# A change to a kernel

A Trainium2 kernel in raw Bass. Each change is traced through the code before it is run; then its result is given, and at the end why.

## The inputs

From the reference program:

~~~python
D_MODEL = 1024
BATCH = 1
SEQ = 512
DEPTH = 1
D_MIX = D_MODEL
ATTN_HEAD_DIM = 64
ATTN_HEADS = (D_MIX // 2) // ATTN_HEAD_DIM
ATTN_KV_HEADS = 2
ATTN_WIDTH = ATTN_HEADS * ATTN_HEAD_DIM
ATTN_KV_WIDTH = ATTN_KV_HEADS * ATTN_HEAD_DIM
WINDOW = 128
BLOCK = 128
ROPE_THETA = 10000.0
GLA_HEADS = 4
GLA_WIDTH = D_MIX - ATTN_WIDTH
GLA_DV = GLA_WIDTH // GLA_HEADS
GLA_DK = GLA_DV // 2
GLA_QK_WIDTH = GLA_HEADS * GLA_DK
GLA_GATE_RANK = 16
GLA_GATE_TAU = 16.0
GLA_CHUNK = 64
D_FF = 2816
PLE_DIM = 256
EPS = 1e-6
IN_SIZES = (ATTN_WIDTH, ATTN_KV_WIDTH, ATTN_KV_WIDTH,
            GLA_QK_WIDTH, GLA_QK_WIDTH, GLA_WIDTH, GLA_GATE_RANK, GLA_WIDTH)
D_IN = sum(IN_SIZES)
DEPTH_2 = 2
CHUNK = 64
Q_BLOCK = 128
ROPE_THETA_2 = 500000.0
ROPE_FRACTION = 4
NORM_EPS = 1e-6
N_MIXERS = 2
DIFF_HEAD_DIM = 64
DIFF_HEADS = D_MODEL // (2 * DIFF_HEAD_DIM)
DIFF_V_DIM = 2 * DIFF_HEAD_DIM
DSA_HEAD_DIM = 64
DSA_HEADS = D_MODEL // DSA_HEAD_DIM
DSA_Q_RANK = D_MODEL // 4
def setup_inputs(seed=0):
    out = dict(first_inputs(seed))
    for name, value in second_inputs(seed + 1).items():
        if name != "x":
            out[name + "_2"] = value
    return out
def setup_inputs(seed=0):
    import zlib
    import numpy as np
    out = dict(_drawn_inputs(seed))
    spreads = {}
    factors = {'q_norm': 7.131,
     'k_norm': 6.378,
     'attn_sinks': 7.237,
     'gla_b_gate': 2.745,
     'ple_gate_norm': 4.716,
     'norm_mix_2': 2.681,
     'norm_mlp_2': 2.733,
     'diff_q_norm_2': 5.074,
     'diff_k_norm_2': 5.011,
     'diff_lam_k1_2': 6.801,
     'diff_subln_2': 4.07,
     'dsa_cq_norm_2': 7.723,
     'dsa_q_norm_2': 8.0,
     'dsa_k_norm_2': 8.0}
    for name, (base, spread) in spreads.items():
        noise = np.random.default_rng([zlib.crc32(name.encode()), seed]).standard_normal(out[name].shape)
        drawn = base * np.exp(spread * noise) if base else spread * noise
        out[name] = __import__('jax').numpy.asarray(drawn.astype(out[name].dtype))
    for name, factor in factors.items():
        out[name] = (out[name] * factor).astype(out[name].dtype)
    return out
~~~

## The kernel

This version passes the check below. Parts that the changes do not touch are left out, as marked.

~~~python
from contextlib import ExitStack
import math
import numpy as np
import concourse.bass as bass
from concourse import mybir
F32 = mybir.dt.float32
F32R = mybir.dt.float32r
BF16 = mybir.dt.bfloat16
I32 = mybir.dt.int32
U8 = mybir.dt.uint8
ALU = mybir.AluOpType
ACT = mybir.ActivationFunctionType
AX = mybir.AxisListType
P = 128
D = 1024
S = 512
KT = D // P
NT = S // P
# ... lines 19 to 31 left out
G_FFN1, G_MIX, G_FFN2, G_PLEG, G_PLE, G_MIX0, G_MLP0, G_MIX1, G_MLP1 = range(0, 72, 8)
G_QN, G_KN, G_GLA, G_DQ, G_DK, G_SUB, G_SQ, G_SK, G_CQ, G_BG, G_LQ, G_LK, G_SINK = (
    72, 73, 74, 75, 76, 77, 78, 79, 80, 82, 84, 85, 86)
G_ROWS = 87
# ... lines 36 to 94 left out
def program(nc, io, out):
# ... lines 96 to 98 left out
    with ctx:
        def sb(name, shape, dt=F32):
            return ctx.enter_context(nc.sbuf_tensor(name, shape, dt))
        sems = {}
        def sem(name):
            if name not in sems:
                sems[name] = ctx.enter_context(nc.semaphore(name))
            return sems[name]
        x_res = sb("x_res", [P, KT, S])
# ... lines 108 to 120 left out
        free_x = alias("free_x", [P, 2 * KT, S], F32, 0)
# ... lines 122 to 127 left out
        buf_a = sb("buf_a", [P, 2, S])
        buf_b = sb("buf_b", [P, 2, S])
        buf_c = sb("buf_c", [P, 2, S])
# ... lines 131 to 136 left out
        gains = sb("gains", [P, G_ROWS])
        gcol = sb("gcol", [P, 8])
        ident = sb("ident", [P, P])
# ... lines 140 to 145 left out
        mean = sb("mean", [P, P])
        eps = sb("eps", [P, 1])
        one = sb("one", [P, 1])
        sm = sb("sm", [P, 96])
        psum = ctx.enter_context(nc.psum_tensor("psum", [P, 8, S], F32))
        bank = [psum[:, i, :] for i in range(8)]
        TILES = {"gq": 5, "gla": 4, "dq": 16, "sub": 8, "cq": 2, "kx": 1, "qi": 4, "sq": 16}
        ROPE, SPLIT, NORM = ("gq", "dq", "kx", "qi", "sq"), ("gla", "sub", "cq"), tuple(t for t in TILES if t != "qi")
        def use(name, kind, v=0):
            if name in ("a2", "a3"):
                per = {"_oc": KT, "_hi": 0}.get(kind, KT * NT)
                return sem("pairs" + kind), v + (per if name == "a3" else 0)
            users = (NORM if kind in ("_sq", "_msq", "_bc", "_nrm", "_rms", "_rs") else
                     ROPE if kind in ("_rot", "_sin", "_cos") else
                     SPLIT if kind == "_hi" else ("gla",) if kind == "_pre" else tuple(TILES))
            each = (lambda n: 1) if kind in ("_rms", "_rs") else TILES.get
            return sem("norm" + kind), v + sum(each(n) for n in users[:users.index(name)])
# ... lines 163 to 171 left out
        def hi(e, c, j=0):
            if c >= NB:
                return
            e.wait_ge(sem(f"landed{c % 2}"), 16 * j + 16 * (c // 2 + 1))
            if c >= 2:
                e.wait_ge(sem("pe_blk"), 2 * j + (c - 1))
            e.activation(w_hi[:, c % 2, :], w_raw[:, c % 2, :], ACT.Copy).then_inc(sem("hi_done"), 1)
        def lo(e, c, j=0):
            if c >= NB:
                return
            e.wait_ge(sem("hi_done"), 2 * j + (c + 1))
            e.tensor_tensor(w_lo[:, c % 2, :], w_raw[:, c % 2, :], w_hi[:, c % 2, :].bitcast(F32),
                            ALU.subtract).then_inc(sem("lo_done"), 1)
# ... lines 185 to 188 left out
        def _(sp):
# ... lines 190 to 201 left out
            sp.dma_start(ident[:], io["c_ident"]).then_inc(sem("const_a"), 16)
# ... lines 203 to 309 left out
        emb = arena[:, 1536:5632].rearrange("p (k t) -> p k t", t=S)
        sig = arena[:, 5632:9728].rearrange("p (k t) -> p k t", t=S)
# ... lines 312 to 346 left out
        def _(pe):
            def mm(out, lhsT, rhs, start=True, stop=True):
                return pe.matmul(out, lhsT, rhs, start=start, stop=stop)
# ... lines 350 to 353 left out
            def begin(c, j=0):
                wait_lo(pe, c, j)
                if c >= 2 or not isinstance(j, int):
                    pe.wait_ge(sem("evac"), 2 * j + (c - 1))
# ... lines 358 to 413 left out
            def gn_apply(name, rope):
                tiles = GN[name]["tiles"]
                def rotate(i):
# ... lines 417 to 419 left out
                    mm(bank[4 + i % 2], rot[:, rope, :], buf_a[:, i % 2, :]).then_inc(use(name, "_rot")[0], 1)
                pe.wait_ge(*use(name, "_rs", 1))
                for i, (z, o, grp, idx, g) in enumerate(tiles):
                    if i >= 2:
                        pe.wait_ge(*use(name, "_nrm", i - 1))
                    mm(bank[6 + i % 2], spread[:, idx * P:(idx + 1) * P], rs16[grp]).then_inc(use(name, "_bc")[0], 1)
# ... lines 426 to 431 left out
            pe.transpose(bank[7][:, 0:G_ROWS], buf_d[0:G_ROWS, 0, 0:P], ident[0:G_ROWS, 0:G_ROWS]).then_inc(sem("gains_t"), 1)
            pe.wait_ge(sem("x_in"), 16 * NT)
            for k in range(KT):
                if k >= 3:
                    pe.wait_ge(sem("x_copied"), k - 2)
                for n in range(NT):
                    last = pe.transpose(bank[4 + k % 3][:, n * P:(n + 1) * P],
                                        arena[:, n * D + k * P:n * D + (k + 1) * P], ident[:])
                last.then_inc(sem("x_tr"), 1)
            def setup():
                pe.wait_ge(sem("const_c"), 48)
                mm(bank[7], mean[0:1, :], arena[0:1, 1024:1536]).then_inc(sem("pos_mm"), 1)
                pe.wait_ge(sem("lam_prod"), 1)
                mm(bank[6][:, 0:1], arena[:, 2048:2176], sm[:, 64:65])
                mm(bank[6][:, 1:2], arena[:, 2176:2304], sm[:, 64:65])
                mm(bank[6][:, 8:16], mean[0:8, :], sm[0:8, 66:74]).then_inc(sem("lam_mm"), 1)
# ... lines 448 to 463 left out
            pe.wait_ge(sem("evac"), c + 8)
            pe.wait_ge(sem("mix_const"), 32)
            for m in range(2):
                mm(bank[6 + m], wgu[:, m * P:(m + 1) * P], glr).then_inc(sem("gate_mm"), 1)
# ... lines 468 to 470 left out
            pe.wait_ge(sem("evac"), c + 10)
            pe.wait_ge(*use("gq", "_out", 5))
            pe.wait_ge(sem("kswap"), 32)
            def a1_scores(h):
                half, kv = h % 2, h // 4
                hs = slice(HD * half, HD * half + HD)
                keys = ak if half == kv else ak_swap
                if h >= 2:
                    pe.wait_ge(sem("a1_exp"), h - 1)
                for n in range(NT):
                    dst = bank[2 * (h % 2) + n // 2][:, (n % 2) * 256:(n % 2 + 1) * 256]
                    mm(dst, ident_bf[:], first_mask if n == 0 else band_mask, True, False)
                    q = aq[hs, h // 2, n * P:(n + 1) * P]
                    if n == 0:
                        last = mm(dst[:, P:], q, keys[hs, 0:P], False, True)
                    else:
# ... lines 487 to 495 stand in the diff
                    pe.wait_ge(sem("a1_ptc"), h)
                for i in range(2 * NT):
                    last = pe.transpose(bank[4 + i // 4][:, (i % 4) * P:(i % 4 + 1) * P], a1_p(h)[:, i, :], ident[:])
                last.then_inc(sem("a1_t"), 1)
            def a1_values(h):
                t, hs, kv = h // 2, slice(HD * (h % 2), HD * (h % 2) + HD), h // 4
                pe.wait_ge(sem("a1_ptc"), h + 1)
                if t >= 2:
                    pe.wait_ge(sem("a1_out"), t - 1)
                for n in range(NT):
                    for w in ((1,) if n == 0 else (0, 1)):
                        last = mm(bank[6 + t % 2][hs, n * P:(n + 1) * P], av[:, n - 1 + w, kv * HD:(kv + 1) * HD],
# ... lines 508 to 516 stand in the diff
            a1_values(7)
            def gla_pairs(base_bank, kmat, qmat, dq, name):
                for h in range(4):
                    hs = slice(HD * (h % 2), HD * (h % 2) + HD)
                    for J in range(NT - dq):
                        last = mm(bank[base_bank + h][:, J * P:(J + 1) * P],
                                  kmat[hs, h // 2, J * P:(J + 1) * P], qmat[hs, h // 2, (J + dq) * P:(J + dq + 1) * P])
# ... lines 524 to 546 left out
            for h in range(4):
                for I in range(NT):
                    for J in range(I + 1):
                        a = acc_at[:, h, I, :] if I == J else cross_at[:, xoff[I - J] + h * (NT - I + J) + J, :]
                        last = mm(bank[h][:, I * P:(I + 1) * P], gv[:, J, h * P:(h + 1) * P], a, J == 0, J == I)
# ... lines 552 to 558 left out
            ffn("ffn2", GROUPS1, 2, True)
            pe.wait_ge(sem("p_in"), 32)
            for k in range(2):
                for n in range(NT):
                    last = pe.transpose(bank[6 + k][:, n * P:(n + 1) * P], arena[:, n * 256 + k * P:n * 256 + (k + 1) * P], ident[:])
                last.then_inc(sem("p_tr"), 1)
# ... lines 565 to 578 stand in the diff
            for i in range(1, 8):
                blk(c + i)
            for i in range(8, 12):
                tok_blk(c + i)
            gn_stats("dq")
            gn_apply("dq", 1)
            def pairs_attention(name, dsa):
                units = [(g, n) for g in range(KT) for n in range(NT)]
                def scores(u):
                    g, n = units[u]
                    w = (n + 1) * P
                    if u >= 2:
                        pe.wait_ge(*use(name, "_exp", u - 1))
                    for cc in range(2):
                        hs = slice(HD * cc, HD * cc + HD)
                        dst = bank[2 * (u % 2) + cc]
                        mm(dst[:, 0:w], q2[hs, g, n * P:(n + 1) * P], k2[hs, g, 0:w], True, False)
                        if dsa and n:
                            last = mm(dst[:, 0:w], ident_bf[:], kmask[:, n - 1, 0:w], False, True)
                        else:
                            last = mm(dst[:, n * P:w], ident_bf[:], chunk_mask, False, True)
                    last.then_inc(use(name, "_s")[0], 1)
                def transposes(u):
                    g, n = units[u]
                    pe.wait_ge(*use(name, "_prob", u + 1))
                    if dsa:
                        if u >= 1:
                            pe.wait_ge(*use(name, "_ptc", u))
# ... lines 607 to 619 stand in the diff
                    pe.wait_ge(*use(name, "_ptc", u + 1))
                    if n == 0 and g >= 2:
                        pe.wait_ge(*use(name, "_oc", g - 1))
                    for cc in range(2 if dsa else 1):
                        for J in range(n + 1):
                            if dsa:
                                dst = bank[6 + g % 2][HD * cc:HD * cc + HD, n * P:(n + 1) * P]
                                v = v2[:, J, (2 * g + cc) * HD:(2 * g + cc + 1) * HD]
                            else:
                                dst, v = bank[6 + g % 2][:, n * P:(n + 1) * P], v2[:, J, g * P:(g + 1) * P]
# ... lines 630 to 638 stand in the diff
                values(len(units) - 1)
            pe.wait_ge(sem("evac"), c + 12)
            pe.wait_ge(*use("dq", "_out", 16))
            pairs_attention("a2", False)
            gn_stats("sub")
            gn_apply("sub", None)
# ... lines 645 to 654 left out
            pe.wait_ge(sem("evac"), c + 2)
            for n in range(NT):
                last = pe.transpose(bank[6][:, n * P:(n + 1) * P], kw[:, n * P:(n + 1) * P], ident[:])
# ... lines 658 to 665 left out
            for i in range(4):
                if i >= 2:
                    pe.wait_ge(*use("qi", "_sin", i - 1))
                else:
                    pe.wait_ge(*use("kx", "_out", 1))
                    pe.wait_ge(sem("evac"), at["uq"] + 6)
                mm(bank[4 + i % 2], rot[:, 1, :], qi[:, i, :]).then_inc(use("qi", "_rot")[0], 1)
# ... lines 673 to 675 left out
            for n in range(1, NT):
                for hh in range(8):
# ... lines 678 to 680 left out
                    mm(bank[6 + u % 2][:, 0:(n + 1) * P], qi[hs, hh // 2, n * P:(n + 1) * P],
# ... lines 682 to 691 left out
            pe.wait_ge(sem("evac"), NB)
            for n in range(NT):
                for b in range(2):
# ... lines 695 to 697 left out
                    for k in range(4):
                        last = pe.transpose(bank[4 + u % 4][:, k * P:(k + 1) * P], x_res[:, 4 * b + k, n * P:(n + 1) * P], ident[:])
                    last.then_inc(sem("y_tr"), 1)
        @block.scalar
        def _(act):
            def a(out_, in_, f, **kw):
                return act.activation(out_, in_, f, **kw)
            def fin(p, t):
                a(xg_hi[:, t, :], x_res[:, t, :], ACT.Copy, scale=ngain(p, t)).then_inc(sem("xg_hi_done"), 1)
                if t >= 2:
                    act.wait_ge(sem("ssq_done"), 7 * p + max(1, t - 2))
                a(sq[:, t % 2, :], x_res[:, t, :], ACT.Square).then_inc(sem("sq_done"), 1)
# ... lines 710 to 716 left out
            def ffn(name, groups, p, gated, p_next, between=None):
                stats(p)
                for g, tiles in enumerate(groups):
                    c, h0, s0 = at[name, g, "up"], hcount[0], scount[0]
                    hcount[0] += tiles // 2
                    if gated:
                        scount[0] += tiles // 2
                        with act.Fori(0, tiles // 2) as j:
                            act.wait_ge(sem("evac"), 2 * j + (c + 1))
                            a(buf_c[:], buf_a[:], ACT.Silu).then_inc(sem("silu"), 1)
                            hi(act, c + 2, j)
                            act.wait_ge(sem("hmul"), j + (h0 + 1))
                            a(h_hi[:, bass.ds(2 * j, 2), :], buf_d[:], ACT.Copy).then_inc(sem("h_hi_done"), 1)
                            hi(act, c + 3, j)
                    else:
                        with act.Fori(0, tiles // 4) as j:
                            for s_ in range(2):
                                act.wait_ge(sem("hmul"), 2 * j + (h0 + s_ + 1))
                                a(h_hi[:, bass.ds(4 * j + 2 * s_, 2), :], buf_d[:], ACT.Copy).then_inc(sem("h_hi_done"), 1)
                                hi(act, c + 2 + s_, j)
                    c = at[name, g, "down"]
                    for i in range(4):
                        if g == len(groups) - 1 and p_next is not None:
                            act.wait_ge(sem("evac"), c + i + 1)
                            fin(p_next, 2 * i)
                            fin(p_next, 2 * i + 1)
                        hi(act, c + 2 + i)
                    if between and g == 0:
                        between()
            def gn_stats(name):
# ... lines 747 to 752 left out
                for grp in range(len(d["sizes"])):
                    last = a(rs16[grp], bank[4 + grp][0:16, :], ACT.Sqrt, bias=eps[0:16, :])
                last.then_inc(use(name, "_rms")[0], 1)
            def gn_split(name, dst, src, ready):
                for i, (z, o, grp, idx, g) in enumerate(GN[name]["tiles"]):
                    act.wait_ge(*use(name, ready, i + 1))
                    a(dst[:, o, :], src[:, i % 2, :], ACT.Copy).then_inc(use(name, "_hi")[0], 1)
            def tables(k):
                act.wait_ge(sem("angles"), k + 1)
                a(sin_t[:], sin_t[:], ACT.Sin)
                a(cos_t[:], cos_t[:], ACT.Sin).then_inc(sem("tables"), 1)
            def setup():
                act.wait_ge(sem("lam_mm"), 1)
                a(sm[:, 74:76], bank[6][:, 0:2], ACT.Exp).then_inc(sem("lam_exp"), 1)
                tables(0)
            act.wait_ge(sem("memsets"), 1)
            hi(act, 0)
            act.wait_ge(sem("gains_c"), 1)
            for t in range(KT):
                act.wait_ge(sem("x_copied"), t + 1)
                fin(0, t)
            hi(act, 1)
# ... lines 775 to 777 left out
            for i in range(10):
                hi(act, c + 2 + i)
            act.wait_ge(sem("evac"), c + 10)
            for m in range(2):
                a(gog[:, 2 * m:2 * m + 2, :], gog[:, 2 * m:2 * m + 2, :], ACT.Silu).then_inc(sem("gog_silu"), 1)
            act.wait_ge(sem("gate_abs"), 1)
            a(buf_c[:], buf_c[:], ACT.Exp, scale=-1.0).then_inc(sem("gate_exp"), 1)
            act.wait_ge(sem("gate_exp"), 1)
            a(buf_c[:], buf_c[:], ACT.Ln, bias=one[:]).then_inc(sem("gate_ln"), 1)
            gn_stats("gq")
# ... lines 788 to 797 stand in the diff
                  bias=sinks[:, h:h + 1]).then_inc(sem("a1_exp"), 1)
            def a1_ptc(h):
# ... lines 800 to 814 stand in the diff
            for i in range(len(LEVELS)):
                act.wait_ge(sem("gla_d"), i + 1)
                a(dl[i % 2], dl[i % 2], ACT.Exp, scale=1 / 16).then_inc(sem("gla_e"), 1)
            act.wait_ge(sem("gla_d"), 8)
            a(dl[1], dl[1], ACT.Exp, scale=1 / 16).then_inc(sem("gla_e"), 1)
            act.wait_ge(sem("gla_q"), 7)
            act.wait_ge(sem("gla_k"), 7)
            a(dl[0], cum.rearrange("p (m t) -> p m t", t=S), ACT.Exp, scale=1 / 16).then_inc(sem("gla_e"), 1)
            act.wait_ge(sem("gla_d"), 9)
            a(dl[1][:, :, 256:512], dl[1][:, :, 256:512], ACT.Exp, scale=1 / 16).then_inc(sem("gla_e"), 1)
            act.wait_ge(sem("gla_d"), 10)
            a(dl[0][:, :, 384:512], dl[0][:, :, 384:512], ACT.Exp, scale=1 / 16).then_inc(sem("gla_e"), 1)
            at0 = 0
            for dq in (1, 2, 3):
# ... lines 829 to 831 left out
                a(cross_at[:, at0:at0 + 4 * w, :].rearrange("p (h j) i -> p h (j i)", h=4),
                  psum[:, bk:bk + 4, 0:w * P], ACT.Copy).then_inc(sem("gla_xc"), 1)
# ... lines 834 to 836 left out
            gn_split("gla", h_hi, buf_b, "_pre")
            def wout(name, p):
                c = at[name]
                for i in range(4):
                    act.wait_ge(sem("evac"), c + i + 1)
                    fin(p, 2 * i)
                    fin(p, 2 * i + 1)
                    hi(act, c + 2 + i)
# ... lines 845 to 847 left out
            a(h_hi[:, 0:2, :], psum[:, 6:8, :], ACT.Copy).then_inc(sem("p_hi"), 1)
            c = at["proj"]
            act.wait_ge(sem("ssq_done"), 28)
            for i in range(4):
                act.wait_ge(sem("evac"), c + i + 1)
                for t in (2 * i, 2 * i + 1):
                    if t >= 2:
# ... lines 855 to 887 stand in the diff
                    w = (units[u][1] + 1) * P
                    act.wait_ge(*use(name, "_t", u + 1))
                    if u >= 2:
                        act.wait_ge(*use(name, "_pv", u - 1))
                    if dsa:
                        last = a(free_x[:, 8 + 2 * (u % 2):10 + 2 * (u % 2), 0:w], psum[:, 4:6, 0:w], ACT.Copy)
                    else:
                        last = a(free_x[:, 8 + 2 * (u % 2), 0:w], bank[4 + u % 2][:, 0:w], ACT.Copy)
                    last.then_inc(use(name, "_ptc")[0], 1)
                def out_tile(g):
                    act.wait_ge(*use(name, "_pv", 4 * (g + 1)))
                    if dsa:
                        a(h_hi[:, g, :], bank[6 + g % 2], ACT.Copy).then_inc(use(name, "_hi")[0], 1)
# ... lines 901 to 910 stand in the diff
            pairs_attention("a2", False)
            act.wait_ge(*use("a2", "_oc", 8))
            gn_stats("sub")
            gn_split("sub", h_hi, buf_a, "_nrm")
            wout("wout2", 5)
            ffn("mlp0", GROUPS2, 5, False, 6)
            c = at["dsa"]
            stats(6)
            for i in range(10):
                hi(act, c + 2 + i)
            act.wait_ge(sem("evac"), c + 1)
            gn_stats("cq")
            gn_split("cq", cq_hi, buf_a, "_nrm")
            for i in range(6):
                hi(act, at["uq"] + 2 + i)
            gn_stats("kx")
            u = 0
            for n in range(1, NT):
                for hh in range(8):
# ... lines 930 to 933 left out
                    a(buf_c[:, u % 2, 0:w], bank[6 + u % 2][:, 0:w], ACT.Relu).then_inc(sem("dot_relu"), 1)
# ... lines 935 to 939 left out
            for u in range(1, 2 * NT, 2):
# ... lines 941 to 943 left out
                a(arena[:, n * D + b * S:n * D + b * S + S], bank[4 + u % 4], ACT.Copy).then_inc(sem("y_copied"), 1)
        @block.vector
        def _(dve):
            chain = [0]
            def link(ins):
                chain[0] += 1
                ins.then_inc(sem("dve_chain"), 1)
                dve.wait_ge(sem("dve_chain"), chain[0])
            def tt(o, x, y, op):
                return dve.tensor_tensor(o, x, y, op)
            def stt(o, x, s_, y, op0, op1):
                return dve.scalar_tensor_tensor(out=o, in0=x, scalar=s_, in1=y, op0=op0, op1=op1)
# ... lines 956 to 959 left out
            def fin(p, t):
                dve.wait_ge(sem("xg_hi_done"), 8 * p + t + 1)
                stt(xg_lo[:, t, :], x_res[:, t, :], ngain(p, t), xg_hi[:, t, :].bitcast(F32),
                    ALU.mult, ALU.subtract).then_inc(sem("xg_done"), 1)
            def stats(p):
                dve.wait_ge(sem("rms"), p + 1)
                link(dve.reciprocal(rstd[:], rstd[:]))
                if p in (1, 4, 6):
                    link(dve.reciprocal(rstd_tok[:], rstd_tok[:]))
            def evac_scaled(c, dst, j=0, ms=(0, 1)):
# ... lines 970 to 972 left out
                last.then_inc(sem("evac"), 1)
            def evac_tok(c, dst, f0):
# ... lines 975 to 978 left out
                last.then_inc(sem("evac"), 1)
            def residual(c, i, scale, p_next):
# ... lines 981 to 984 left out
                last.then_inc(sem("evac"), 1)
# ... lines 986 to 990 left out
            def ffn(name, groups, p, gated, scale, p_next, between=None):
                stats(p)
                for g, tiles in enumerate(groups):
                    c, h0, s0 = at[name, g, "up"], hcount[0], scount[0]
                    hcount[0] += tiles // 2
                    if gated:
                        scount[0] += tiles // 2
                        with dve.Fori(0, tiles // 2) as j:
# ... lines 999 to 1001 left out
                            dve.wait_ge(sem("evac"), 2 * j + (c + 2))
                            dve.wait_ge(sem("silu"), j + (s0 + 1))
                            tt(buf_d[:], buf_b[:], buf_c[:], ALU.mult).then_inc(sem("hmul"), 1)
# ... lines 1005 to 1008 left out
                    else:
                        with dve.Fori(0, tiles // 4) as j:
                            for s_ in range(2):
                                evac_scaled(c + s_, buf_b, j)
                                dve.wait_ge(sem("evac"), 2 * j + (c + s_ + 1))
                                stt(buf_d[:], buf_b[:], 0.0, buf_b[:], ALU.max, ALU.mult).then_inc(sem("hmul"), 1)
# ... lines 1015 to 1037 left out
            def rope_out(name, i, o):
                dve.wait_ge(*use(name, "_rot", i + 1))
                tt(buf_b[:, i % 2, :], bank[4 + i % 2], sin_t[:], ALU.mult).then_inc(use(name, "_sin")[0], 1)
                dve.wait_ge(*use(name, "_sin", i + 1))
                dve.wait_ge(*use(name, "_cos", i + 1))
                tt(o, buf_b[:, i % 2, :], buf_c[:, i % 2, :], ALU.add).then_inc(use(name, "_out")[0], 1)
# ... lines 1044 to 1051 left out
            def gn_split(name, dhi, dlo, mult=None):
                gn_rsqrt(name)
                for i, (z, o, grp, idx, g) in enumerate(GN[name]["tiles"]):
                    gn_scale(name, i)
                    src = buf_a
                    if mult is not None:
                        dve.wait_ge(*use(name, "_nrm", i + 1))
                        tt(buf_b[:, i % 2, :], buf_a[:, i % 2, :], mult[:, i, :], ALU.mult).then_inc(use(name, "_pre")[0], 1)
                        src = buf_b
                    dve.wait_ge(*use(name, "_hi", i + 1))
                    tt(dlo[:, o, :], src[:, i % 2, :], dhi[:, o, :].bitcast(F32), ALU.subtract).then_inc(use(name, "_out")[0], 1)
# ... lines 1063 to 1066 left out
            def angles(k):
                dve.wait_ge(sem("pos_mm"), k + 1)
                ang, turns, r = buf_a[:, 0, :], buf_a[:, 1, :], buf_b[:, 0, :]
                link(ts(ang, bank[7], 1024.0, inv[:, k:k + 1], ALU.mult, ALU.mult))
                link(ts(turns, ang, 1 / TWO_PI, ROUND, ALU.mult, ALU.add))
                link(ts(turns, turns, -ROUND, None, ALU.add))
                left, src = TWO_PI, ang
                for _ in range(3):
                    part = few_bits(left)
                    link(stt(r, turns, -part, src, ALU.mult, ALU.add))
                    left, src = left - part, r
                link(stt(r, turns, -left, r, ALU.mult, ALU.add))
                link(ts(sin_t[:], r, 3.1415925, -3.1415925, ALU.min, ALU.max))
                link(stt(cos_t[:], sin_t[:], -1.0, sin_t[:], ALU.mult, ALU.max))
                ts(cos_t[:], cos_t[:], -1.0, math.pi / 2, ALU.mult, ALU.add).then_inc(sem("angles"), 1)
            def setup():
# ... lines 1083 to 1086 left out
                ts(sm[0:8, 66:74], ident[0:8, 0:8], gains[0:8, G_SINK:G_SINK + 1], None, ALU.mult).then_inc(sem("lam_prod"), 1)
# ... lines 1088 to 1095 left out
            dve.memset(eps[:], EPS).then_inc(sem("memsets"), 1)
            dve.wait_ge(sem("memsets"), 1)
            dve.wait_ge(sem("gains_t"), 1)
            dve.tensor_copy(gains[:], bank[7][:, 0:G_ROWS]).then_inc(sem("gains_c"), 1)
            dve.wait_ge(sem("gains_c"), 1)
            for i, g in enumerate((G_QN, G_DQ, G_SQ)):
                ts(gcol[:, i:i + 1], gains[:, g:g + 1], HD ** -0.5, None, ALU.mult)
            ts(gcol[:, 3:4], gains[:, G_SUB:G_SUB + 1], 1.0 - LAM_INIT, None, ALU.mult)
            link(dve.tensor_copy(ident_bf[:], ident[:]))
            for t in range(KT):
                dve.wait_ge(sem("x_tr"), t + 1)
                dve.tensor_copy(x_res[:, t, :], bank[4 + t % 3]).then_inc(sem("x_copied"), 1)
                if t:
                    fin(0, t - 1)
            fin(0, KT - 1)
            lo(dve, 0)
            lo(dve, 1)
# ... lines 1113 to 1115 left out
            for i in range(2):
                evac_scaled(c + i, aq[:, 2 * i:2 * i + 2, :])
                lo(dve, c + 2 + i)
            dve.wait_ge(sem("pe_blk"), c + 3)
            tt(ak, two(c + 2, 0), rstd[:], ALU.mult)
            for t in range(NT):
                last = ts(av[:, t, :], two(c + 2, 1)[:, t * P:(t + 1) * P], rstd_tok[:, t:t + 1], None, ALU.mult)
            last.then_inc(sem("evac"), 1)
            lo(dve, c + 4)
            evac_scaled(c + 3, gq)
            lo(dve, c + 5)
            evac_scaled(c + 4, gk)
            lo(dve, c + 6)
            for i in range(2):
                evac_tok(c + 5 + i, gv, i * BC)
                lo(dve, c + 7 + i)
            dve.wait_ge(sem("pe_blk"), c + 8)
            tt(glr, two(c + 7, 0)[0:16, :], rstd[0:16, :], ALU.mult).then_inc(sem("evac"), 1)
            lo(dve, c + 9)
            for i in range(2):
                evac_scaled(c + 8 + i, gog[:, 2 * i:2 * i + 2, :])
                lo(dve, c + 10 + i)
            dve.wait_ge(sem("gate_mm"), 2)
            for m in range(2):
                last = ts(buf_a[:, m, :], bank[6 + m], gains[:, G_BG + m:G_BG + m + 1], None, ALU.add)
            last.then_inc(sem("gate_read"), 1)
            dve.wait_ge(sem("gate_read"), 1)
            ts(buf_b[:], buf_a[:], 0.0, None, ALU.min)
            stt(buf_c[:], buf_a[:], -1.0, buf_a[:], ALU.mult, ALU.max).then_inc(sem("gate_abs"), 1)
            dve.wait_ge(sem("gate_ln"), 1)
            link(tt(buf_a[:], buf_b[:], buf_c[:], ALU.subtract))
            for m in range(2):
                for t in range(NT):
                    last = dve.tensor_tensor_scan(cum[:, m * S + t * P:m * S + (t + 1) * P], one[:].to_broadcast([P, P]),
                                                  buf_a[:, m, t * P:(t + 1) * P], 0.0, ALU.mult, ALU.add)
            link(last)
            gn_rope("gq")
            def a1_max(h):
                so = 16 * (h % 2)
                dve.wait_ge(sem("a1_s"), h + 1)
                link(dve.tensor_reduce(sm[:, so:so + 4],
                                       psum[:, 2 * (h % 2):2 * (h % 2) + 2, :].rearrange("p a (b k) -> p (a b) k", k=2 * P),
                                       AX.X, ALU.max))
                ts(sm[:, so + 4:so + 8], sm[:, so:so + 4], sinks[:, h:h + 1], -1.0, ALU.max, ALU.mult).then_inc(sem("a1_m"), 1)
            def a1_norm(h):
                so = 16 * (h % 2)
# ... lines 1162 to 1177 stand in the diff
            link(dve.memset(free_x[:, 0:4, :], 0.0))
            dve.wait_ge(sem("mix_const"), 32)
            link(dve.tensor_copy(level[:].rearrange("p a c -> p (a c)"), free_h[:, 12:14, :].rearrange("p a c -> p (a c)")))
            def gla_diff(i):
                s_ = LEVELS[i]
                b = cum.rearrange("p (b w s) -> p b w s", w=2, s=s_)
# ... lines 1184 to 1189 left out
                tt(d[:, :, 0, :], ref.to_broadcast([P, nb_, s_]), b[:, :, 0, :], ALU.subtract)
                tt(d[:, :, 1, :], b[:, :, 1, :], ref.to_broadcast([P, nb_, s_]), ALU.subtract).then_inc(sem("gla_d"), 1)
            def gla_keys(i):
# ... lines 1193 to 1195 left out
                tt(kl[i % 2], gk, dl[i % 2], ALU.mult).then_inc(sem("gla_k"), 1)
            def gla_acc(i):
                dve.wait_ge(sem("gla_s"), i + 1)
                dve.copy_predicated(free_x[:, 0:4, :].rearrange("p a (b q) -> p (a b) q", q=P),
                                    level[:, i:i + 1, :].to_broadcast([P, 16, P]),
                                    psum[:, 4 * (i % 2):4 * (i % 2) + 4, :].rearrange("p a (b q) -> p (a b) q", q=P)
# ... lines 1202 to 1219 left out
            tt(dl[1].rearrange("p m (t s) -> p (m t) s", s=P), tot.to_broadcast([P, 2 * NT, P]), cb, ALU.subtract).then_inc(sem("gla_d"), 1)
# ... lines 1221 to 1223 left out
            tt(gkx, gk, dl[1], ALU.mult).then_inc(sem("gla_kx"), 1)
            dve.wait_ge(sem("gla_kx"), 1)
            for m in range(2):
                last = tt(d1[:, m, 2:4, :], c4[:, m, 2:4, :], c4[:, m, 1:3, P - 1:P].to_broadcast([P, 2, P]), ALU.add)
            last.then_inc(sem("gla_d"), 1)
            dve.wait_ge(sem("gla_q"), 8)
            for m in range(2):
                last = tt(d0[:, m, 3, :], c4[:, m, 3, :], c4[:, m, 2, P - 1:P].to_broadcast([P, P]), ALU.add)
            link(last)
            for m in range(2):
                last = tt(d0[:, m, 3, :], d0[:, m, 3, :], c4[:, m, 1, P - 1:P].to_broadcast([P, P]), ALU.add)
# ... lines 1235 to 1246 left out
            dve.tensor_tensor(h_lo[:, 0:2, :], psum[:, 6:8, :], h_hi[:, 0:2, :].bitcast(F32), ALU.subtract).then_inc(sem("p_lo"), 1)
            c = at["proj"]
            for i in range(4):
                dve.wait_ge(sem("pe_blk"), c + i + 1)
                for m in range(2):
                    last = dve.tensor_copy(emb[:, 2 * i + m, :], two(c + i, m))
                last.then_inc(sem("evac"), 1)
# ... lines 1254 to 1282 stand in the diff
            for i in range(4):
                evac_tok(c + 8 + i, v2, i * BC)
                lo(dve, c + 10 + i)
            dve.wait_ge(sem("tables"), 2)
            gn_rope("dq")
# ... lines 1288 to 1307 stand in the diff
                            dve.wait_ge(*use(name, "_t", u - 1))
                        stt(d, p1, sm[:, so + 5:so + 6], p0, ALU.mult, ALU.add).then_inc(use(name, "_prob")[0], 1)
                def out_tile(g):
# ... lines 1311 to 1320 stand in the diff
                    out_tile(KT - 1)
            pairs_attention("a2", False)
            gn_split("sub", h_hi, h_lo)
            for i in range(4):
                residual(at["wout2"], i, 1.0, 5)
            ffn("mlp0", GROUPS2, 5, False, 1.0, 6)
# ... lines 1327 to 1329 left out
            lo(dve, c + 2)
            evac_scaled(c + 1, kw.unsqueeze(1), ms=(0,))
            lo(dve, c + 3)
            for i in range(4):
                evac_scaled(c + 2 + i, k2[:, 2 * i:2 * i + 2, :])
                lo(dve, c + 4 + i)
            for i in range(4):
                evac_tok(c + 6 + i, v2, i * BC)
                lo(dve, c + 8 + i)
# ... lines 1339 to 1343 left out
            for i in range(6):
# ... lines 1345 to 1348 left out
                last.then_inc(sem("evac"), 1)
                lo(dve, c + 2 + i)
# ... lines 1351 to 1354 left out
            for n in range(1, NT):
                w = (n + 1) * P
                sc = buf_d[:, 0, 0:w]
                for hh in range(8):
                    dve.wait_ge(sem("dot_relu"), u + 1)
                    if hh == 0:
                        ts(sc, buf_c[:, u % 2, 0:w], widx[:, n, 0:1], None, ALU.mult).then_inc(sem("dot_acc"), 1)
                    else:
                        dve.wait_ge(sem("dot_acc"), u)
                        stt(sc, buf_c[:, u % 2, 0:w], widx[:, n, hh:hh + 1], sc, ALU.mult, ALU.add).then_inc(sem("dot_acc"), 1)
                    u += 1
                dve.wait_ge(sem("dot_acc"), u)
                link(tt(sc[:, n * P:], sc[:, n * P:], chunk_mask, ALU.add))
# ... lines 1368 to 1387 left out
        def _(pool):
            def add_squares(ready, done, r0, d0, dst):
                for t in range(1, KT):
                    pool.wait_ge(sem(ready), r0 + t + 1)
                    if t == 1:
                        ins = pool.tensor_tensor(dst, sq[:, 0, :], sq[:, 1, :], ALU.add)
                    else:
                        pool.wait_ge(sem(done), d0 + t - 1)
                        ins = pool.tensor_tensor(dst, dst, sq[:, t % 2, :], ALU.add)
                    ins.then_inc(sem(done), 1)
            def fin(p):
                add_squares("sq_done", "ssq_done", 8 * p, 7 * p, ssq[:])
            def rope_cos(name, srcs, ready):
                for i, src in enumerate(srcs):
# ... lines 1402 to 1405 left out
                    pool.tensor_tensor(buf_c[:, i % 2, :], src, cos_t[:], ALU.mult).then_inc(use(name, "_cos")[0], 1)
# ... lines 1407 to 1415 left out
            pool.wait_ge(sem("tables"), 1)
# ... lines 1417 to 1426 left out
            pool.wait_ge(sem("tables"), 2)
# ... lines 1428 to 1432 left out
            pool.wait_ge(sem("evac"), at["uq"] + 6)
# ... lines 1434 to 1455 left out
~~~

## The check

Each version is built for the chip and then run in the instruction-level simulator with its race detector on. The run must end, and the outputs must be finite and agree with the reference within bounds. A version can fail by a data race, a semaphore race, a deadlock, NaN or inf, wrong values, a read of memory that it has not written, or a refusal by the build. The simulator fills memory that was never written with NaN and refuses most reads of bytes that still belong to an earlier tile.

## Change 1, to the kernel above

~~~diff
--- before.py
+++ after.py
@@ -487,9 +487,9 @@
                         last = mm(dst, q, keys[hs, (n - 1) * P:(n + 1) * P], False, True)
                 last.then_inc(sem("a1_s"), 1)
             def a1_pt(h):
-                return free_x[:, 4 + 2 * (h % 2):6 + 2 * (h % 2), :].rearrange("p a (b q) -> p (a b) q", q=P)
+                return free_x[:, 6 + 2 * (h % 2):8 + 2 * (h % 2), :].rearrange("p a (b q) -> p (a b) q", q=P)
             def a1_p(h):
-                return free_x[:, 2 * (h % 2):2 * (h % 2) + 2, :].rearrange("p a (b q) -> p (a b) q", q=P)
+                return free_x[:, 2 * (h % 3):2 * (h % 3) + 2, :].rearrange("p a (b q) -> p (a b) q", q=P)
             def a1_transpose(h):
                 pe.wait_ge(sem("a1_prob"), h + 1)
                 if h >= 1:
@@ -508,9 +508,10 @@
                                   a1_pt(h)[:, 2 * n + w, :], w == 0 or n == 0, w == 1)
                 last.then_inc(sem("a1_pv"), 1)
             a1_scores(0)
+            a1_scores(1)
             for h in range(8):
-                if h < 7:
-                    a1_scores(h + 1)
+                if h < 6:
+                    a1_scores(h + 2)
                 a1_transpose(h)
                 if h >= 1:
                     a1_values(h - 1)
@@ -565,14 +566,14 @@
             pe.wait_ge(sem("p_lo"), 1)
             for i in range(4):
                 blk(at["proj"] + i, a=(h_hi, h_lo), nk=2)
+            pe.wait_ge(sem("emb_ssq"), 7)
+            mm(bank[5], mean[:], buf_c[:, 0, :]).then_inc(sem("emb_ms"), 1)
+            pe.wait_ge(sem("pos_f32"), 1)
+            mm(bank[7], mean[0:1, :], buf_b[0:1, 1, :]).then_inc(sem("pos_mm"), 1)
             blk(at["gate"], waits=xg_waits(3))
             stats(3)
             for i in range(1, 4):
                 blk(at["gate"] + i)
-            pe.wait_ge(sem("emb_ssq"), 7)
-            mm(bank[5], mean[:], buf_c[:, 0, :]).then_inc(sem("emb_ms"), 1)
-            pe.wait_ge(sem("pos_f32"), 1)
-            mm(bank[7], mean[0:1, :], buf_b[0:1, 1, :]).then_inc(sem("pos_mm"), 1)
             c = at["diff"]
             blk(c, waits=xg_waits(4))
             stats(4)
@@ -607,13 +608,13 @@
                         for cc in range(2):
                             for J in range(n + 1):
                                 last = pe.transpose(bank[4 + cc][:, J * P:(J + 1) * P],
-                                                    free_x[:, 2 * (u % 2) + cc, J * P:(J + 1) * P], ident[:])
+                                                    free_x[:, 2 * (u % 3) + cc, J * P:(J + 1) * P], ident[:])
                     else:
                         if u >= 2:
                             pe.wait_ge(*use(name, "_ptc", u - 1))
                         for J in range(n + 1):
                             last = pe.transpose(bank[4 + u % 2][:, J * P:(J + 1) * P],
-                                                free_x[:, 4 + u % 2, J * P:(J + 1) * P], ident[:])
+                                                free_x[:, 6 + u % 2, J * P:(J + 1) * P], ident[:])
                     last.then_inc(use(name, "_t")[0], 1)
                 def values(u):
                     g, n = units[u]
@@ -630,9 +631,10 @@
                             last = mm(dst, v, free_x[:, 8 + 2 * (u % 2) + cc, J * P:(J + 1) * P], J == 0, J == n)
                     last.then_inc(use(name, "_pv")[0], 1)
                 scores(0)
+                scores(1)
                 for u in range(len(units)):
-                    if u + 1 < len(units):
-                        scores(u + 1)
+                    if u + 2 < len(units):
+                        scores(u + 2)
                     transposes(u)
                     if u >= 1:
                         values(u - 1)
@@ -788,10 +790,10 @@
             def a1_exp(h):
                 so = 16 * (h % 2)
                 act.wait_ge(sem("a1_m"), h + 1)
-                if h >= 2:
-                    act.wait_ge(sem("a1_t"), h - 1)
+                if h >= 3:
+                    act.wait_ge(sem("a1_t"), h - 2)
                 for n in range(NT):
-                    a(free_x[:, 2 * (h % 2) + n // 2, (n % 2) * 256:(n % 2 + 1) * 256],
+                    a(free_x[:, 2 * (h % 3) + n // 2, (n % 2) * 256:(n % 2 + 1) * 256],
                       bank[2 * (h % 2) + n // 2][:, (n % 2) * 256:(n % 2 + 1) * 256], ACT.Exp,
                       bias=sm[:, so + 4 + n:so + 5 + n], accum_out=sm[:, so + 8 + n:so + 9 + n])
                 a(sm[:, so + 12:so + 16], sm[:, so + 4:so + 8], ACT.Exp,
@@ -800,15 +802,16 @@
                 act.wait_ge(sem("a1_t"), h + 1)
                 if h >= 2:
                     act.wait_ge(sem("a1_pv"), h - 1)
-                a(free_x[:, 4 + 2 * (h % 2):6 + 2 * (h % 2), :], psum[:, 4:6, :], ACT.Copy).then_inc(sem("a1_ptc"), 1)
+                a(free_x[:, 6 + 2 * (h % 2):8 + 2 * (h % 2), :], psum[:, 4:6, :], ACT.Copy).then_inc(sem("a1_ptc"), 1)
             def a1_hi(t):
                 act.wait_ge(sem("a1_pv"), 2 * t + 2)
                 a(h_hi[:, t, :], bank[6 + t % 2], ACT.Copy).then_inc(sem("a1_hi"), 1)
             a1_exp(0)
+            a1_exp(1)
             for h in range(8):
-                if h < 7:
-                    a1_exp(h + 1)
                 a1_ptc(h)
+                if h < 6:
+                    a1_exp(h + 2)
                 if h % 2 == 0 and h >= 2:
                     a1_hi(h // 2 - 1)
             a1_hi(3)
@@ -855,33 +858,38 @@
                         act.wait_ge(sem("emb_ssq"), max(1, t - 2))
                     a(sq[:, t % 2, :], emb[:, t, :], ACT.Square).then_inc(sem("emb_sq"), 1)
                 hi(act, c + 2 + i)
+            act.wait_ge(sem("emb_ms"), 1)
+            a(buf_c[:, 1, :], bank[5], ACT.Sqrt, bias=eps[:]).then_inc(sem("emb_rms"), 1)
             stats(3)
             c = at["gate"]
             for i in range(4):
                 act.wait_ge(sem("evac"), c + i + 1)
                 a(sig[:, 2 * i:2 * i + 2, :], buf_a[:], ACT.Sigmoid).then_inc(sem("sig"), 1)
-                hi(act, c + 2 + i)
-            act.wait_ge(sem("emb_ms"), 1)
-            a(buf_c[:, 1, :], bank[5], ACT.Sqrt, bias=eps[:]).then_inc(sem("emb_rms"), 1)
-            tables(1)
+                if i < 3:
+                    hi(act, c + 2 + i)
             for t in range(KT):
                 act.wait_ge(sem("ple_x"), t + 1)
+                if t == 0:
+                    act.wait_ge(sem("evac"), c + 4)
                 fin(4, t)
+            hi(act, c + 5)
             c = at["diff"]
             stats(4)
             for i in range(12):
                 hi(act, c + 2 + i)
+                if i == 2:
+                    tables(1)
             act.wait_ge(sem("evac"), c + 8)
             gn_stats("dq")
             def pairs_attention(name, dsa):
                 units = [(g, n) for g in range(KT) for n in range(NT)]
                 def exp(u):
-                    w, so = (units[u][1] + 1) * P, 16 * (u % 2)
+                    w, so = (units[u][1] + 1) * P, 8 * (u % 4)
                     act.wait_ge(*use(name, "_m", u + 1))
-                    if u >= 2:
-                        act.wait_ge(*use(name, "_t", u - 1))
+                    if u >= 3:
+                        act.wait_ge(*use(name, "_t", u - 2))
                     for cc in range(2):
-                        last = a(free_x[:, 2 * (u % 2) + cc, 0:w], bank[2 * (u % 2) + cc][:, 0:w], ACT.Exp,
+                        last = a(free_x[:, 2 * (u % 3) + cc, 0:w], bank[2 * (u % 2) + cc][:, 0:w], ACT.Exp,
                                  bias=sm[:, so + cc:so + cc + 1], accum_out=sm[:, so + 2 + cc:so + 3 + cc])
                     last.then_inc(use(name, "_exp")[0], 1)
                 def ptc(u):
@@ -901,10 +909,11 @@
                     else:
                         a(q2[:, g, :], bank[6 + g % 2], ACT.Copy).then_inc(use(name, "_oc")[0], 1)
                 exp(0)
+                exp(1)
                 for u, (g, n) in enumerate(units):
-                    if u + 1 < len(units):
-                        exp(u + 1)
                     ptc(u)
+                    if u + 2 < len(units):
+                        exp(u + 2)
                     if n == 1 and g >= 1:
                         out_tile(g - 1)
                 out_tile(KT - 1)
@@ -1162,16 +1171,17 @@
                 dve.wait_ge(sem("a1_exp"), h + 1)
                 link(tt(sm[:, so + 8:so + 12], sm[:, so + 8:so + 12], sm[:, so + 12:so + 16], ALU.add))
                 link(dve.reciprocal(sm[:, so + 8:so + 12], sm[:, so + 8:so + 12]))
-                pv = free_x[:, 2 * (h % 2):2 * (h % 2) + 2, :].rearrange("p a (b k) -> p (a b) k", k=2 * P)
+                pv = free_x[:, 2 * (h % 3):2 * (h % 3) + 2, :].rearrange("p a (b k) -> p (a b) k", k=2 * P)
                 tt(pv, pv, sm[:, so + 8:so + 12].unsqueeze(2).to_broadcast([P, 4, 2 * P]), ALU.mult).then_inc(sem("a1_prob"), 1)
             def a1_lo(t):
                 dve.wait_ge(sem("a1_hi"), t + 1)
                 tt(h_lo[:, t, :], bank[6 + t % 2], h_hi[:, t, :].bitcast(F32), ALU.subtract).then_inc(sem("a1_out"), 1)
             a1_max(0)
+            a1_max(1)
             for h in range(8):
-                if h < 7:
-                    a1_max(h + 1)
                 a1_norm(h)
+                if h < 6:
+                    a1_max(h + 2)
                 if h % 2 == 0 and h >= 2:
                     a1_lo(h // 2 - 1)
             a1_lo(3)
@@ -1254,29 +1264,32 @@
                 lo(dve, c + 2 + i)
             dve.wait_ge(sem("p_in"), 32)
             dve.tensor_copy(buf_b[0:1, 1, :], arena[0:1, 1024:1536].bitcast(I32)).then_inc(sem("pos_f32"), 1)
+            dve.wait_ge(sem("emb_rms"), 1)
+            link(dve.reciprocal(buf_c[:, 1, :], buf_c[:, 1, :]))
+            for t in range(KT):
+                last = stt(emb[:, t, :], emb[:, t, :], gains[:, G_PLE + t:G_PLE + t + 1], buf_c[:, 1, :], ALU.mult, ALU.mult)
+            link(last)
             stats(3)
             c = at["gate"]
             for i in range(4):
-                if i:
-                    dve.wait_ge(sem("sig"), i)
                 evac_scaled(c + i, buf_a)
-                lo(dve, c + 2 + i)
-            dve.wait_ge(sem("sig"), 4)
-            angles(1)
-            dve.wait_ge(sem("emb_rms"), 1)
-            link(dve.reciprocal(buf_c[:, 1, :], buf_c[:, 1, :]))
+                dve.wait_ge(sem("sig"), i + 1)
+                ei, si = emb[:, 2 * i:2 * i + 2, :], sig[:, 2 * i:2 * i + 2, :]
+                link(tt(ei, ei, si, ALU.mult))
+                for t in (2 * i, 2 * i + 1):
+                    tt(x_res[:, t, :], x_res[:, t, :], emb[:, t, :], ALU.add).then_inc(sem("ple_x"), 1)
+                if i < 3:
+                    lo(dve, c + 2 + i)
             for t in range(KT):
-                link(stt(buf_a[:, t % 2, :], emb[:, t, :], gains[:, G_PLE + t:G_PLE + t + 1], buf_c[:, 1, :], ALU.mult, ALU.mult))
-                link(tt(buf_a[:, t % 2, :], buf_a[:, t % 2, :], sig[:, t, :], ALU.mult))
-                tt(x_res[:, t, :], x_res[:, t, :], buf_a[:, t % 2, :], ALU.add).then_inc(sem("ple_x"), 1)
-                if t:
-                    fin(4, t - 1)
-            fin(4, KT - 1)
+                fin(4, t)
+            lo(dve, c + 5)
             c = at["diff"]
             stats(4)
             for i in range(4):
                 evac_scaled(c + i, q2[:, 2 * i:2 * i + 2, :])
                 lo(dve, c + 2 + i)
+                if i == 2:
+                    angles(1)
             for i in range(4):
                 evac_scaled(c + 4 + i, k2[:, 2 * i:2 * i + 2, :])
                 lo(dve, c + 6 + i)
@@ -1288,20 +1301,20 @@
             def pairs_attention(name, dsa):
                 units = [(g, n) for g in range(KT) for n in range(NT)]
                 def smax(u):
-                    w, so = (units[u][1] + 1) * P, 16 * (u % 2)
+                    w, so = (units[u][1] + 1) * P, 8 * (u % 4)
                     dve.wait_ge(*use(name, "_s", u + 1))
                     dve.tensor_reduce(sm[:, so:so + 2], psum[:, 2 * (u % 2):2 * (u % 2) + 2, 0:w], AX.X, ALU.max,
                                       negate=True).then_inc(use(name, "_m")[0], 1)
                 def norm(u):
-                    w, so = (units[u][1] + 1) * P, 16 * (u % 2)
+                    w, so = (units[u][1] + 1) * P, 8 * (u % 4)
                     dve.wait_ge(*use(name, "_exp", u + 1))
                     link(dve.reciprocal(sm[:, so + 4:so + 6], sm[:, so + 2:so + 4]))
-                    p0, p1 = (free_x[:, 2 * (u % 2) + cc, 0:w] for cc in range(2))
+                    p0, p1 = (free_x[:, 2 * (u % 3) + cc, 0:w] for cc in range(2))
                     if dsa:
                         ts(p0, p0, sm[:, so + 4:so + 5], None, ALU.mult)
                         ts(p1, p1, sm[:, so + 5:so + 6], None, ALU.mult).then_inc(use(name, "_prob")[0], 1)
                     else:
-                        d = free_x[:, 4 + u % 2, 0:w]
+                        d = free_x[:, 6 + u % 2, 0:w]
                         ts(p0, p0, sm[:, so + 4:so + 5], None, ALU.mult)
                         link(tt(sm[:, so + 5:so + 6], sm[:, so + 5:so + 6], gcol[:, 4:5], ALU.mult))
                         if u >= 2:
@@ -1311,10 +1324,11 @@
                     dve.wait_ge(*use(name, "_hi", g + 1))
                     tt(h_lo[:, g, :], bank[6 + g % 2], h_hi[:, g, :].bitcast(F32), ALU.subtract).then_inc(use(name, "_oc")[0], 1)
                 smax(0)
+                smax(1)
                 for u, (g, n) in enumerate(units):
-                    if u + 1 < len(units):
-                        smax(u + 1)
                     norm(u)
+                    if u + 2 < len(units):
+                        smax(u + 2)
                     if dsa and n == 1 and g >= 1:
                         out_tile(g - 1)
                 if dsa:
~~~

### Trace

1. The hunks in order.
   - a1 on PE: `a1_pt` moves from `free_x` slots 4-7 to 6-9, and `a1_p` goes from two pairs to three (slots 0-5). Scores run two heads ahead.
   - PLE on PE: the `emb_ms` matmul (bank 5) and `pos_mm` (bank 7) move before the gate blocks.
   - Pairs on PE: probabilities use slots 0-5, the difference tile uses 6-7, and scores run two units ahead.
   - ACT a1: `a1_exp` uses slot `h % 3`, waits `a1_t >= h-2`, and runs after `a1_ptc`.
   - ACT PLE: `emb_rms` comes earlier. `hi(c+5)` moves after `fin(4)`, and `tables(1)` moves into diff.
   - ACT pairs: `so = 8*(u%4)`, three slots.
   - DVE a1: `a1_norm(h)` comes before `a1_max(h+2)`.
   - DVE PLE: `emb` is scaled and gated in place, `x_res` is updated inside the gate loop, and `angles(1)` moves into diff.
   - DVE pairs: matching slots and order.

2. a1 start, for deadlock. PE issues scores(0) and scores(1), then scores(2) waits `a1_exp >= 1`. DVE runs max(0) and max(1) on `a1_s` 1 and 2. ACT runs exp(0) and exp(1) on `a1_m` 1 and 2. DVE norm(0) needs `a1_exp` 1 and gives `a1_prob` 1; PE transpose(0) gives `a1_t` 1; ACT ptc(0) follows. Then exp(2) needs `a1_m` 3 from max(2), which needs `a1_s` 3, already issued. The start moves.

3. a1 middle, h=4. PE scores(6) waits `a1_exp` 5, given by exp(4) in ACT trip 2. transpose(4) waits `a1_prob` 5. values(3) waits `a1_ptc` 4 from ACT trip 3. In trip 5, values(4) waits `a1_out` 1 from `a1_lo(0)` in DVE trip 2. That needs `a1_hi(0)`, whose `a1_pv >= 2` comes from values(1) in PE trip 2. The last score is head 7 at h=5, and `if h < 6` agrees on all three engines. No cycle.

4. Does `a1_exp(3)` overwrite probabilities of head 0 too early? It waits `a1_t >= 1`, so transpose(0) has read slots 0-1. exp(7) waits `a1_t >= 5`, and its slot `7 % 3 = 1` belonged to head 4, whose transpose is the fifth. The count is exact. `a1_pt(h)` is still protected by `a1_pv >= h-1`.

5. The a1 statistics keep two `sm` sets. Could exp(2) overwrite sums that norm(0) reads? exp(2) waits `a1_m` 3, posted by max(2), which follows norm(0) on the strict FIFO VectorE queue. The last instruction of norm(0) precedes the linked reduction of max(2), whose chain semaphore is awaited before the posting instruction. Could max(2) overwrite biases that exp(0) reads? `a1_s` 3 comes from scores(2), behind `a1_exp` 1. Both directions are ordered. The same wait protects banks 0-1.

6. Slots 8-9 are new in a1 and 4-5 are new in the DSA pass. The declarations of `cum`, `ak_swap` and `kmask` are left out, so no overlap can be shown. After a1, DVE writes slots 0-3 only after `a1_lo(3)`, behind `a1_pv` 8, which also covers the reads of slots 8-9. The bound is 16 slots.

7. Pairs. exp(3) waits `_t >= 1`, so slot pair 0 is free; exp(31) waits `_t >= 29`, and unit 28 had slot `28 % 3 = 1 = 31 % 3`. The `d` slot `6 + u%2` is protected by `_t >= u-1`. Slots 0-5, 6-7 and 8-11 are disjoint. The statistics need columns so to so+5 with so = 0, 8, 16 or 24, which is disjoint and below the lambda columns at 64. Banks: scores(u+2) waits `_exp >= u+1`. Orderly.

8. Pairs, progress. PE trip u does scores(u+2), transposes(u), values(u-1); ACT does ptc(u), exp(u+2); DVE does norm(u), smax(u+2). scores(u+2) needs exp(u), issued two trips back. At u=9, values(8) needs `_oc` 1 from out_tile(0) in trip 5, which needs `_pv` 4 from PE trip 4. The end, u=31, drains. The a2 `out_tile(g)` writes `q2[:, g]` after all four values of g, so scores reading ahead touch only later g.

9. PLE entry. PE waits `emb_ssq` 7, fed by ACT squares issued before ACT's new `emb_ms` wait. `pos_f32` is posted by DVE after the proj evacuations, before its `emb_rms` wait. Bank 7 still held the transposed p, but PE passed `p_lo` 1, which implies `p_hi`. Could `stats(3)` on PE write bank 5 while ACT reads it? The bank used by `stats` is left out. So is whether `stats(4)` touches bank 7 before the later `angles(1)` read. Neither is shown as a conflict.

10. In-place `emb`. `emb_rms` implies all eight squares were read. The reciprocal is linked, and the eight scalings end with `link(last)`. For i=0, evac gives `buf_a`, `sig >= 1` follows, the product is linked, then `x_res` 0-1 are added. The next evac into `buf_a` comes after the sigmoid's completion. For i=3 the tiles are 6-7. The arithmetic is still emb·gain·rms·sig.

11. Does the early `ple_x` let ACT overwrite `xg_hi` while gate blocks read it? `if t == 0: act.wait_ge(sem("evac"), c + 4)` closes this: DVE's fourth evacuation waits for the fourth block. DVE `fin(4, t)` writes `xg_lo` after that evacuation. `ssq` was consumed too, because the gate evacuation needs `rstd` from `stats(3)`.

12. Weight split counts. Gate hi/lo cover c+2 to c+4, then c+5 once on each engine; diff starts at c'+2 = c+6. None is skipped or repeated. hi(c+5) needs `pe_blk` c+4, which is met. In diff, ACT reaches `tables(1)` after hi(c'+4); DVE reaches `angles(1)` after lo(c'+4), with `pos_mm` 2 already posted. No circular wait.

13. Buffers of the moved `angles(1)`: `buf_a`, `buf_b` slot 0, `sin_t` and `cos_t`. The diff evacuations write `q2`, so `buf_a` is idle after sigmoid 4. `gn_rope("dq")` follows `tables` 2. ACT runs `gn_stats("dq")` after `tables(1)`, behind `evac` c+8, which DVE posts after the angles.

14. No fault follows from the printed lines. The riskiest visible access is the early rewrite of `xg_hi`, closed by the `evac` c+4 wait. The remaining risk is in the unseen aliases and the `stats` banks. The forecast is a pass.

Verdict before the run: it passes the check (chance of passing: 80 in 100).

### Result

The version passed the check.

## Why change 1 passed

A near version failed with a data race:

~~~text
RaceCondition: Single-core race (core 0)
WRITE(xg_hi_49) without proper synchronization with prior op READ(xg_hi_49) which is PE instruction #4542, but this WRITE is only synchronized with PE instructions through #4536.
Prior Instruction I-4098 :  PE Matmult out=[dt.float32@psum_set+1536:[[4096, 128], [1, 512]]] in=[dt.float32r@xg_hi_49_set:[[4096, 128], [1, 512]], dt.float32r@w_lo_set+2176:[[4096, 128], [1, 128]]] start_tensor_calc=False stop_tensor_calc=False tile_size=(128, 128) tile_position=(0, 0) 
[cut]
~~~

From that version to this one:

~~~diff
--- before.py
+++ after.py
@@ -866,8 +866,12 @@
                 act.wait_ge(sem("evac"), c + i + 1)
                 a(sig[:, 2 * i:2 * i + 2, :], buf_a[:], ACT.Sigmoid).then_inc(sem("sig"), 1)
-                for t in (2 * i, 2 * i + 1):
-                    act.wait_ge(sem("ple_x"), t + 1)
-                    fin(4, t)
-                hi(act, c + 2 + i)
+                if i < 3:
+                    hi(act, c + 2 + i)
+            for t in range(KT):
+                act.wait_ge(sem("ple_x"), t + 1)
+                if t == 0:
+                    act.wait_ge(sem("evac"), c + 4)
+                fin(4, t)
+            hi(act, c + 5)
             c = at["diff"]
             stats(4)
@@ -1275,7 +1279,9 @@
                 for t in (2 * i, 2 * i + 1):
                     tt(x_res[:, t, :], x_res[:, t, :], emb[:, t, :], ALU.add).then_inc(sem("ple_x"), 1)
-                fin(4, 2 * i)
-                fin(4, 2 * i + 1)
-                lo(dve, c + 2 + i)
+                if i < 3:
+                    lo(dve, c + 2 + i)
+            for t in range(KT):
+                fin(4, t)
+            lo(dve, c + 5)
             c = at["diff"]
             stats(4)
~~~

The easiest place to break is the rewrite of `xg_hi` for norm 4. `fin(4, t)` on ACT copies into `xg_hi[:, t, :]`, but the four gate blocks still read those tiles as operand for norm 3. `ple_x` 1 is now posted inside the gate loop, after only the first gate evacuation, so it says nothing about gate blocks two to four.

In the near version ACT ran `fin(4, t)` inside the gate loop, behind `act.wait_ge(sem("ple_x"), t + 1)` and that trip's wait for `evac` at `c + i + 1`, so in the first three trips nothing covered the last gate block. Its message names a write of `xg_hi` against PE read #4542, ordered only through #4536. The writer is likely the `ACT.Copy` in `fin`. The read is a matmul of `xg_hi` with `w_lo` into offset 1536, bank 3, a middle step of an accumulation.

The passing version moves every `fin(4, t)` behind the whole gate loop, whose last trip waits for `evac` at `c + 4`, the evacuation of the last gate block. The added `act.wait_ge(sem("evac"), c + 4)` at `t == 0` repeats that wait, so the move is what repairs the order. DVE's `fin` calls also leave the loop. Left inside, the first would wait for `xg_hi_done` while ACT waited for an `evac` that DVE had yet to post: a deadlock, not run. `hi(act, c + 5)` and `lo(dve, c + 5)` feed the second diff block, so they can follow. The deciding rule, that a rewrite must be ordered after every earlier read, comes from the message.

The trace in hindsight. The forecast was right. Step 11 decided it: it asked whether the early `ple_x` lets ACT overwrite `xg_hi` and closed this with the `evac` wait at `c + 4`. That order holds, but steps 11 and 14 credit the `t == 0` line, while the loop's last trip has already waited for the same count. That step takes the `pe_blk` wait inside `evac_scaled` from a left-out body; the pass fits it. Step 12 counted the split of gate and diff weights correctly.

Steps 6 and 9 left open the aliases of `free_x` slots 8-9 and 4-5, and the bank used by `stats`. The simulator run found no conflict in either; it settles nothing about the chip.

To carry over. When a consumer loop is fused into the loop over weight blocks, check that rewriting the shared matmul operand waits for the last block that reads it, not for the first partial result. Then check that the other engine can still post that wait.
